# A change to a kernel

A Trainium2 kernel in Tile. Each change is traced through the code before it is run; then its result is given, and at the end why.

## The inputs

From the reference program:

~~~python
D_MODEL = 1024
BATCH = 1
SEQ = 512
DEPTH = 2
D_FF = 2816
EPS = 1e-6
N_EVEN = (DEPTH + 1) // 2
N_ODD = DEPTH // 2
GLA_HEADS = 4
GLA_VAL = D_MODEL // 2
GLA_DV = GLA_VAL // GLA_HEADS
GLA_DK = GLA_DV // 2
GLA_KEY = GLA_HEADS * GLA_DK
GLA_GATE_RANK = 16
GLA_TAU = 16.0
GLA_CHUNK = 64
POOL_WINDOWS = (2, 4, 8, 16)
POOL_GROUPS = 4
POOL_WIDTH = D_MODEL // 2
POOL_GDIM = POOL_WIDTH // POOL_GROUPS
IN0_WIDTH = 2 * GLA_KEY + 2 * GLA_VAL + GLA_GATE_RANK + POOL_WIDTH
NSA_HDIM = 64
NSA_HEADS = D_MODEL // NSA_HDIM
NSA_KV_GROUPS = 2
NSA_HPG = NSA_HEADS // NSA_KV_GROUPS
NSA_KV = NSA_KV_GROUPS * NSA_HDIM
CMP_BLOCK = 32
CMP_STRIDE = 16
CMP_HIDDEN = 256
SLC_BLOCK = 64
SLC_TOP = 16
WINDOW = 512
Q_BLOCK = 128
IN1_WIDTH = NSA_HEADS * NSA_HDIM + 6 * NSA_KV + 3 * NSA_HEADS
NEG = -1e30
FORCE = 1e4
kernel_name = "hybrid_gla_pool_nsa_macaron"
_first_inputs = setup_inputs
~~~

The reference program's inputs, by name, type and shape:

~~~text
x: float32 [1, 512, 1024]
norm_ffn1: float32 [2, 1024]
ffn1_wg: float32 [2, 1024, 2816]
ffn1_wu: float32 [2, 1024, 2816]
ffn1_wd: float32 [2, 2816, 1024]
norm_mix: float32 [2, 1024]
norm_ffn2: float32 [2, 1024]
ffn2_wg: float32 [2, 1024, 2816]
ffn2_wu: float32 [2, 1024, 2816]
ffn2_wd: float32 [2, 2816, 1024]
a_w_in: float32 [1, 1024, 2064]
a_gate_w2: float32 [1, 16, 256]
a_gate_b: float32 [1, 256]
a_gla_norm: float32 [1, 128]
a_pool_w: float32 [1, 4, 128, 128]
a_pool_scale: float32 [1, 512]
a_w_out: float32 [1, 1024, 1024]
c_w_in: float32 [1, 1024, 1840]
c_cmp_pe: float32 [1, 32, 64]
c_cmpk_w1: float32 [1, 2048, 256]
c_cmpk_w2: float32 [1, 256, 64]
c_cmpv_w1: float32 [1, 2048, 256]
c_cmpv_w2: float32 [1, 256, 64]
c_w_out: float32 [1, 1024, 1024]
final_norm: float32 [1024]
~~~

## The kernel

This version passes the check below. Parts that the changes do not touch are left out, as marked.

~~~python
from contextlib import ExitStack
import concourse.bass as bass
import concourse.tile as tile
from concourse import mybir
F32 = mybir.dt.float32
F32R = mybir.dt.float32r
BF = mybir.dt.bfloat16
U32 = mybir.dt.uint32
AF = mybir.ActivationFunctionType
OP = mybir.AluOpType
AX = mybir.AxisListType
PSUM = bass.MemoryType.PSUM
T = 512
# ... lines 14 to 36 stand in the diff
        out.append(((nm,), 1024, True))
    for i in range(4):
        out.append((("v", i), 1024, True))
    for i in (3, 2, 1, 0):
        out.append((("p", i), 1024, True))
    for i in range(4):
        out.append((("gg", i), 1024, True))
# ... lines 44 to 47 left out
    for nm in ("kc", "vc"):
# ... lines 49 to 65 left out
def _build(ctx, tc, nc, a, stages):
    if stages is None:
        stages = ("f0", "m0", "f1", "f2", "m1", "f3", "fin")
    pool = lambda name, bufs=1, **kw: tc.tile_pool(name=name, bufs=bufs, **kw)
    cst = ctx.enter_context(pool("cst"))
    res = ctx.enter_context(pool("res"))
    xp = ctx.enter_context(pool("xp", 8))
    wp = ctx.enter_context(pool("wp", 3))
    npl = ctx.enter_context(pool("npl", 1))
    ctx.enter_context(tc.manual_schedule())
    V, S, P, TE = nc.vector, nc.scalar, nc.gpsimd, nc.tensor
# ... lines 77 to 81 left out
    vec = cst.tile([128, -(-N_VEC // 64) * 64], F32, name="vec")
    ident = cst.tile([128, 128], F32, name="ident")
# ... lines 84 to 86 left out
    zero = cst.tile([128, 64], F32, name="zero")
    V.memset(zero, 0.0)
    V.memset(mhalf, -0.5)
    ones_r = cst.tile([128, 128], F32R, name="ones_r")
    V.tensor_copy(ones_r, ones)
    warm = cst.tile([1, 64], F32, name="warm")[:, 0:1]
    S.activation(warm, ones[0:1, 0:1], AF.Silu)
    units = [u for u in unit_shapes()]
    def used(key):
        if key[0] in ("g", "u", "d"):
            return f"f{key[1]}" in stages
        if key[0] in ("kc", "vc", "ks", "kw", "vsw", "w1", "qq", "co"):
            return "m1" in stages
        return "m0" in stages
    offs, off = [], 0
    for key, n, sp in units:
        offs.append(off)
        off += 128 * n
    sel = [i for i, (key, n, sp) in enumerate(units) if used(key)]
    class Stream:
        def __init__(self):
            self.i = self.nd = self.ncv = 0
            self.pool_lo = False
            self.raw, self.hi, self.lo = {}, {}, {}
        def dma_parts(self, parts):
            key, n, sp = units[sel[0]]
            t = wp.tile([128, 1024], F32, name="wr", bufs=NRAW)
            src = bass.AP(tensor=a["wts"].tensor, offset=a["wts"].offset + offs[sel[0]], ap=[[n, 128], [1, n]])
            self.raw[0] = t
            self.nd = 1
            for c in range(parts):
                c = slice(n * c // parts, n * (c + 1) // parts)
                nc.sync.dma_start(t[:, c], src[:, c])
                yield
        def dma(self, upto):
            while self.nd < min(upto, len(sel)):
                j = self.nd
                if j >= NRAW:
# ... lines 125 to 161 stand in the diff
                self.half(512)
        def next(self, *key):
            j = self.i
            assert units[sel[j]][0] == key, (units[sel[j]][0], key)
            self.i += 1
            self.dma(j + 1)
            self.conv(j + 1)
            return self.hi.pop(j, None), self.lo.pop(j, None), self.raw.pop(j)
        def pump(self, ahead=2):
            self.dma(self.i + ahead)
            self.conv(self.i + ahead)
            self.dma(self.i + 5)
    W = Stream()
    class Norm:
        def __init__(self, gi):
            self.gi = gi
# ... lines 178 to 190 stand in the diff
            else:
                sq = npl.tile([128, T], F32, name="sq", bufs=2)
                S.activation(sq, h[k], AF.Square)
                eng.tensor_tensor(self.ssum, self.ssum, sq, op=OP.add)
            self.n += 1
        def add(self, k):
            self.split(k)
            self.square(k)
        def add_final(self, k, c):
            g = vec[:, self.gi * 8 + k:self.gi * 8 + k + 1]
            if k < KB - 1:
                self.square(k)
                S.activation(h[k], h[k], AF.Copy, scale=g)
                return
            if c.start == 0:
                self.last = npl.tile([128, T], F32, name="sq", bufs=2)
                self.hg = npl.tile([128, T], F32, name="rstd")
            S.activation(self.last[:, c], h[k][:, c], AF.Square)
            if c.stop == T:
                V.tensor_scalar(self.hg, h[k], g, None, op0=OP.mult)
        def finish1(self, ps):
            self.rcol = rms_cols(self.ssum, 1.0 / D, ps)
            self.dg = rms_diag(self.rcol)
# ... lines 214 to 233 stand in the diff
    def rms_rows(dg, ps, pool_, name, bufs):
        TE.matmul(ps, ones_r, dg[0], start=True, stop=False)
        TE.matmul(ps, ones_r, dg[1], start=False, stop=True)
        t = pool_.tile([128, T], F32, name=name, bufs=bufs)
        S.activation(t, ps, AF.Copy)
        return t
    def mm3(out, wh, wl, xh, xl, first, last):
        TE.matmul(out, wh, xh, start=first, stop=False)
        TE.matmul(out, wh, xl, start=False, stop=False)
        TE.matmul(out, wl, xh, start=False, stop=last)
    def proj(out, w, nm, ncol=128, mid=None):
        hi, lo, _ = w
        for k in range(KB):
            if k == 6 and mid:
# ... lines 248 to 322 stand in the diff
            early = c.enter_context(ExitStack())
            se = early.enter_context(pool("m0e", 1, reuse_waits="tile"))
            ps = c.enter_context(pool("m0p", 2, space=PSUM, reuse_waits="tile"))
            cmask = sb.tile([128, 128], F32, name="cmask")
            nc.sync.dma_start(cmask, a["gmask"])
            gw2 = sb.tile([48, 256], F32, name="gw2")
# ... lines 329 to 332 left out
            P.memset(smask, 1.0)
            P.memset(smask[:, 0:T:64], 0.0)
            attT = []
            for i in range(4):
                t = sb.tile([128, T], F32, name=f"attT{i}")
                P.memset(t, 0.0)
                attT.append(t)
            def pj():
                return ps.tile([128, T], F32, name="pj", bufs=2)
            def at():
                return ps.tile([128, T], F32, name="at", bufs=2)
            pgr = ps.tile([128, T], F32, name="po", bufs=3)
            ghl = W.next("gr")[0]
            for k in range(KB):
                TE.matmul(pgr[0:48, :], ghl[:, k * 48:(k + 1) * 48], nm.xh[k], start=k == 0, stop=False,
                          skip_group_check=True)
                TE.matmul(pgr[0:16, :], ghl[:, k * 48:k * 48 + 16], nm.xl[k], start=False, stop=k == KB - 1,
                          skip_group_check=True)
            W.pump()
            nm.finish1(at())
            pk0 = pj()
            proj(pk0, W.next("k0"), nm)
            rstd = nm.finish2(at())
            rcol = nm.rcol
            grT = se.tile([48, T], F32, name="grT")
            V.tensor_mul(grT, pgr[0:48, :], rstd[0:48, :])
            kT, qT = [], []
            def evac(name, p, scale=None):
                t = se.tile([128, T], F32, name=name)
                if scale is None:
                    V.tensor_mul(t, p, rstd)
                else:
                    V.scalar_tensor_tensor(t, p, scale, rstd, op0=OP.mult, op1=OP.mult)
                return t
            kT.append(evac("kT0", pk0))
            W.pump()
            pk1 = pj()
            proj(pk1, W.next("k1"), nm)
            kT.append(evac("kT1", pk1))
            W.pump()
            bT, kend, qdec, kinv, dec = [], [], [], [], []
            zz = []
            for b in range(2):
                pz = at()
                TE.matmul(pz, gw2[:, b * 128:(b + 1) * 128], grT, start=True, stop=True)
                z = sb.tile([128, T], F32, name="w", bufs=5)
                S.activation(z, pz, AF.Identity, bias=vec[:, C_GATEB + b:C_GATEB + b + 1])
                na = sb.tile([128, T], F32, name="w", bufs=5)
                V.scalar_tensor_tensor(na, z, -1.0, z, op0=OP.mult, op1=OP.min)
                S.activation(na, na, AF.Exp)
                zz.append((z, na))
            for b in range(2):
                z, na = zz[b]
                S.activation(na, na, AF.Ln, bias=one_c[:, 0:1])
                V.scalar_tensor_tensor(z, z, 0.0, na, op0=OP.min, op1=OP.subtract)
# ... lines 388 to 398 left out
            for b in range(2):
# ... lines 400 to 403 left out
                e2 = sb.tile([128, T], F32, name="w", bufs=5)
# ... lines 405 to 432 left out
            for i in range(4):
                hi, lo, _ = W.next("v", i)
# ... lines 435 to 459 left out
            sl = c.enter_context(pool("m0l", 1, reuse_waits="tile"))
# ... lines 461 to 469 left out
            sg = {}
            def gproj(i):
# ... lines 472 to 475 left out
                sg[i] = sl.tile([128, T], F32, name="sg", bufs=2)
# ... lines 477 to 480 left out
            def pproj(i):
# ... lines 482 to 485 left out
                src, step = x, 1
                for q in range(i + 1):
                    dst = wsum[2 + i % 2] if q == i else wsum[q % 2]
                    P.tensor_tensor(dst[:, 16:], src[:, 16:], src[:, 16 - step:16 - step + T], op=OP.add)
                    src, step = dst, step * 2
                win[i] = (x, src)
                W.pump()
            def pmean(i):
                x, src = win[i]
                t = sb.tile([128, T], F32, name="w", bufs=5)
                V.scalar_tensor_tensor(t, src[:, 16:], 1.0 / (2 << i), x[:, 16:], op0=OP.mult, op1=OP.subtract)
                t2 = sb.tile([128, 64], F32, name="pd2", bufs=2)[:, 0:16]
# ... lines 498 to 500 left out
                pl = sl.tile([128, T], F32R, name="pl")
# ... lines 502 to 553 left out
                r_ = rms_rows(og[hd][3], ps.tile([128, T], F32, name="pn", bufs=1), sb, "w", 5)
# ... lines 555 to 601 left out
            def out(d, pd, w, ks_):
                hi, lo, _ = w
                for k in ks_:
                    mm3(pd, hi[:, k * 128:(k + 1) * 128], lo[:, k * 128:(k + 1) * 128], mh[k], ml[k], k == 7, k == 3)
# ... lines 606 to 621 left out
    def mixer1(nm, nxt):
        with ExitStack() as c:
            sb = c.enter_context(pool("m1s", 1, reuse_waits="tile"))
# ... lines 625 to 645 left out
            op_ = c.enter_context(pool("m1o", 1, reuse_waits="tile"))
            o = [op_.tile([128, T], F32, name=f"o{m}") for m in range(KB)]
            aq = c.enter_context(pool("m1u", 1, reuse_waits="tile"))
# ... lines 649 to 687 left out
            def values(tb, part, bank=None):
                if part == 0:
                    pvs[tb] = bank or ps.tile([128, T], F32, name="O", bufs=2)
                p = pvs[tb]
                hi, lo, _ = vsw[part]
                for k in range(VPART[part], VPART[part + 1]):
                    c = slice((k - VPART[part]) * 304, (k - VPART[part] + 1) * 304)
                    xh, xl = nm.xh[k][:, tb * 128:(tb + 1) * 128], nm.xl[k][:, tb * 128:(tb + 1) * 128]
                    mm3(p[:, 0:304], xh, xl, hi[:, c], lo[:, c], k == 0, k == KB - 1)
# ... lines 697 to 706 left out
            with ExitStack() as c2:
                s2 = c2.enter_context(pool("m1t", 1, reuse_waits="tile"))
                ps = c2.enter_context(pool("m1p", 2, space=PSUM, reuse_waits="tile"))
# ... lines 710 to 715 left out
                    return ps.tile([128, T], F32, name="pn", bufs=2)
# ... lines 717 to 779 left out
                    u = aq.tile([62, 256], F32, name="gu", bufs=2)
# ... lines 781 to 825 left out
                pk = ps.tile([128, T], F32, name="T", bufs=2)
# ... lines 827 to 860 left out
            ps = c.enter_context(pool("m1q", 1, space=PSUM, reuse_waits="tile"))
            att_ = c.enter_context(ExitStack())
            at_ = att_.enter_context(pool("m1a", 1, reuse_waits="tile"))
# ... lines 864 to 870 left out
                bk = ps.tile([128, T], F32, name="S", bufs=3)
# ... lines 872 to 890 left out
                    St[u] = at_.tile([128, 64], F32, name="st", bufs=3)[:, 0:16]
                    Pt[u] = at_.tile([128, 1280], F32, name="P", bufs=3)
# ... lines 893 to 910 left out
                bk = ps.tile([128, T], F32, name="T", bufs=2)
# ... lines 912 to 951 left out
                    p = ps.tile([128, T], F32, name="S", bufs=3)
# ... lines 953 to 974 left out
                    p = ps.tile([128, T], F32, name="S", bufs=3)
# ... lines 976 to 1079 left out
            sp = c.enter_context(pool("m1x", 1, reuse_waits="tile"))
# ... lines 1081 to 1094 left out
    first = W.dma_parts(4)
# ... lines 1096 to 1103 left out
    nm = Norm(gains[stages[0]])
# ... lines 1105 to 1112 left out
    for i, s in enumerate(stages):
        if s == "fin":
            with ExitStack() as c:
                ps = c.enter_context(pool("zp", 8, space=PSUM, reuse_waits="tile"))
                ob_ = c.enter_context(pool("zo", 1, reuse_waits="tile"))
# ... lines 1118 to 1120 left out
                def sums(x, first):
                    for tb in range(4):
                        TE.matmul(p[:, tb:tb + 1], x[:, tb * 128:(tb + 1) * 128], ones[:, 0:1],
                                  start=first and tb == 0, stop=not first, skip_group_check=True)
# ... lines 1125 to 1135 left out
                var = npl.tile([128, 64], F32, name="var", bufs=2)[:, 0:4]
                V.tensor_scalar(var, p[:, 0:4], 1.0 / D, EPS, op0=OP.mult, op1=OP.add)
                rc = npl.tile([128, 64], F32, name="rc", bufs=2)[:, 0:4]
# ... lines 1139 to 1153 left out
        last = i == len(stages) - 1
        nxt = Norm(gains[stages[i + 1]] if not last else 0)
        sp = last or stages[i + 1] != "fin"
# ... lines 1157 to 1162 left out
        nm = nxt
# ... lines 1164 to 1169 left out
    A = lambda n: np.asarray(i[n])
# ... lines 1171 to 1175 left out
    fs = [sum(PARTS[:p]) for p in range(len(PARTS))]
    wout, cout = A("a_w_out")[0], A("c_w_out")[0]
    w1 = [A("c_cmpk_w1")[0], A("c_cmpv_w1")[0]]
    for key, n, sp in unit_shapes():
# ... lines 1180 to 1189 left out
        elif t in ("q0", "q1", "k0", "k1"):
# ... lines 1191 to 1201 left out
        elif t in ("kc", "vc", "ks", "kw"):
# ... lines 1203 to 1216 left out
    wts = np.concatenate(parts)
# ... lines 1218 to 1224 left out
    rc = np.stack([f(1) / np.minimum(np.arange(16) + 1, 2 << g).astype(f) for g in range(4)]).reshape(1, 64)
    vec = np.concatenate(
        [col(A("norm_ffn1")[0]), col(A("norm_ffn1")[1]), col(A("norm_mix")[0]), col(A("norm_mix")[1]),
         col(A("norm_ffn2")[0]), col(A("norm_ffn2")[1]), col(A("final_norm")),
         col(A("a_gate_b")[0]), col(A("a_gla_norm")[0]), col(A("a_pool_scale")[0]), vany, rowm, pe, w2[0], w2[1],
         np.repeat(rc, 128, 0)], axis=1).astype(f)
# ... lines 1231 to 1237 left out
        hi = (b & np.uint32(0xFFFFF000)).view(f)
# ... lines 1239 to 1241 left out
        hi, lo = split(-slopes[n] * t.astype(f))
        sh, sl = split(np.full(T, slopes[n], f))
# ... lines 1244 to 1274 left out
~~~

## The check

Each version is built for the chip and then run in the instruction-level simulator with its race detector on. The run must end, and the outputs must be finite and agree with the reference within bounds. A version can fail by a data race, a semaphore race, a deadlock, NaN or inf, wrong values, a read of memory that it has not written, or a refusal by the build. The simulator fills memory that was never written with NaN and refuses most reads of bytes that still belong to an earlier tile. Tile gives a tile its slot at its first write; tiles of one tag take their slots in the order in which the code first writes them, while other ready work may be reordered; a deadlock over slots is found when the kernel is built. The race detector takes semaphore waits and drains, with what follows from them, as order. Queue order serves between TensorE's matmuls and transposes, except in the row-tile case below; on another engine it does not order a compute instruction's write after an earlier compute instruction's read, whatever the distance. It also counts as data races, when nothing orders them, two engines on one PSUM bank and 32-partition quadrant, reads included; two matmuls from different row tiles of one tiling mode into one bank and quadrant; and two Pool instructions in which different Q7 cores both read or both write the same 16 partitions, the cores being counted from each operand's start partition. A wait on an engine's compute instruction covers its earlier compute instructions. Most reads of SBUF or PSUM bytes last written under another tensor's name are refused, padding included.

## Change 1, to the kernel above

~~~diff
--- before.py
+++ after.py
@@ -14,23 +14,38 @@
 D = 1024
 F = 2816
 KB = D // 128
-PARTS = (8, 7, 7)
+PARTS = (4, 4, 4, 4, 6)
+PLAIN = 2
+DORD = (0, 4, 1, 5, 2, 6, 3, 7)
 EPS = 1e-6
 C_GATEB, C_GLAN, C_POOLS, C_VANY, C_ROWM, C_PE, C_W2, C_RC = 56, 58, 59, 63, 64, 66, 82, 338
 N_VEC = 402
 NRAW = 3
 VPART = (0, 3, 6, 8)
+def half_step():
+    ev = [(t, 2 * q + e) for q in range(PLAIN) for t in "gu" for e in range(2)]
+    m0, end = 2 * PLAIN, len(PARTS) - 1
+    d = [("d", p, i, 0, PARTS[p]) for p in range(end) for i in DORD]
+    for m in range(m0, 22):
+        x, y = (d.pop(0) if d and m > m0 else None for _ in range(2))
+        if m == m0:
+            ev += [(n, m) for n in (1, 2, 5, 6)]
+        else:
+            ev += [e for e in ((1, m), (2, m), (7, m - 1), (5, m), x, (6, m), (3, m - 1), (4, m - 1), y) if e]
+    ev += [(7, 21), (3, 21), (4, 21)] + [("d", end, i, 0, 4) for i in DORD[:2]]
+    return ev + [("d", end, i, 4 * (n < 2), PARTS[end]) for n, i in enumerate(DORD)]
 def unit_shapes():
     out = []
     def ffn(j):
-        f0 = 0
-        for p, n in enumerate(PARTS):
-            for f in range(f0, f0 + n):
-                out.append((("g", j, f), 1024, True))
-                out.append((("u", j, f), 1024, True))
-            for d in range(KB):
-                out.append((("d", j, p, d), n * 128, True))
-            f0 += n
+        for e in half_step():
+            if e[0] in ("g", "u"):
+                out.append(((e[0], j, e[1]), 1024, True))
+            elif e[0] == 1:
+                q, t = divmod(e[1], 2)
+                for f in (2 * q, 2 * q + 1):
+                    out.append((("gu"[t], j, f), 1024, True))
+            elif e[0] == "d" and e[3] == 0:
+                out.append((("d", j, e[1], e[2]), PARTS[e[1]] * 128, True))
     ffn(0)
     out.append((("gr",), 128, True))
     for nm in ("k0", "k1", "q0", "q1"):
@@ -125,37 +140,46 @@
                     o = j - NRAW
                     if o >= (self.ncv if units[sel[o]][2] else self.i):
                         return
-                key, n, sp = units[sel[j]]
-                t = wp.tile([128, 1024], F32, name="wr", bufs=NRAW)
-                src = bass.AP(tensor=a["wts"].tensor, offset=a["wts"].offset + offs[sel[j]],
-                              ap=[[n, 128], [1, n]])
-                nc.sync.dma_start(t[:, :n], src)
-                self.raw[j] = t
+                self.fetch(j, wp.tile([128, 1024], F32, name="wr", bufs=NRAW))
                 self.nd += 1
+        def fetch(self, j, t):
+            key, n, sp = units[sel[j]]
+            src = bass.AP(tensor=a["wts"].tensor, offset=a["wts"].offset + offs[sel[j]], ap=[[n, 128], [1, n]])
+            nc.sync.dma_start(t[:, :n], src)
+            self.raw[j] = t
         def half(self, c0, w=512):
             j = self.ncv
             if j >= len(sel):
                 return
-            key, n, sp = units[sel[j]]
             if c0 + w >= 1024:
                 self.ncv += 1
-            if sp and c0 < n:
-                if c0 == 0:
-                    self.hi[j] = wp.tile([128, 1024], F32R, name="wh")
-                    self.lo[j] = wp.tile([128, 1024], F32R, name="wl")
-                hi, lo, c = self.hi[j], self.lo[j], slice(c0, min(c0 + w, n))
-                if key[0] == "gr":
-                    q = hi[:, 0:384].rearrange("p (a b) -> p a b", b=48)
-                    r = self.raw[j][:, 0:128].rearrange("p (a b) -> p a b", b=16)
-                    S.activation(q[:, :, 0:16], r, AF.Copy)
-                    S.activation(q[:, :, 16:32], zero[:, None, 0:16].to_broadcast([128, 8, 16]), AF.Copy)
-                    V.tensor_sub(q[:, :, 32:48], r, f32(q[:, :, 0:16]))
-                    return
+            if units[sel[j]][2] and c0 < units[sel[j]][1]:
+                self.half_hi(j, c0, w)
+                self.half_lo(j, c0, w)
+        def half_hi(self, j, c0, w=512):
+            key, n, sp = units[sel[j]]
+            if j not in self.hi:
+                self.hi[j] = wp.tile([128, 1024], F32R, name="wh")
+                self.lo[j] = wp.tile([128, 1024], F32R, name="wl")
+            hi, c = self.hi[j], slice(c0, min(c0 + w, n))
+            if key[0] == "gr":
+                q = hi[:, 0:384].rearrange("p (a b) -> p a b", b=48)
+                r = self.raw[j][:, 0:128].rearrange("p (a b) -> p a b", b=16)
+                S.activation(q[:, :, 0:16], r, AF.Copy)
+                S.activation(q[:, :, 16:32], zero[:, None, 0:16].to_broadcast([128, 8, 16]), AF.Copy)
+            else:
                 S.activation(hi[:, c], self.raw[j][:, c], AF.Copy)
-                if self.pool_lo:
-                    P.tensor_tensor(lo[:, c], self.raw[j][:, c], f32(hi[:, c]), op=OP.subtract)
-                else:
-                    V.tensor_sub(lo[:, c], self.raw[j][:, c], f32(hi[:, c]))
+        def half_lo(self, j, c0, w=512):
+            key, n, sp = units[sel[j]]
+            hi, lo, c = self.hi[j], self.lo[j], slice(c0, min(c0 + w, n))
+            if key[0] == "gr":
+                q = hi[:, 0:384].rearrange("p (a b) -> p a b", b=48)
+                r = self.raw[j][:, 0:128].rearrange("p (a b) -> p a b", b=16)
+                V.tensor_sub(q[:, :, 32:48], r, f32(q[:, :, 0:16]))
+            elif self.pool_lo:
+                P.tensor_tensor(lo[:, c], self.raw[j][:, c], f32(hi[:, c]), op=OP.subtract)
+            else:
+                V.tensor_sub(lo[:, c], self.raw[j][:, c], f32(hi[:, c]))
         def conv(self, upto):
             while self.ncv < min(upto, len(sel)):
                 self.half(0)
@@ -178,13 +202,17 @@
             self.xh, self.xl = [None] * KB, [None] * KB
             self.ssum = npl.tile([128, T], F32, name="ssum")
             self.n = 0
+        def gain(self, k):
+            return vec[:, self.gi * 8 + k:self.gi * 8 + k + 1]
+        def split_hi(self, k):
+            self.xh[k] = xp.tile([128, T], F32R, name="xh")
+            self.xl[k] = xp.tile([128, T], F32R, name="xl")
+            S.activation(self.xh[k], h[k], AF.Copy, scale=self.gain(k))
+        def split_lo(self, k):
+            V.scalar_tensor_tensor(self.xl[k], h[k], self.gain(k), f32(self.xh[k]), op0=OP.mult, op1=OP.subtract)
         def split(self, k):
-            g = vec[:, self.gi * 8 + k:self.gi * 8 + k + 1]
-            xh = xp.tile([128, T], F32R, name="xh")
-            xl = xp.tile([128, T], F32R, name="xl")
-            S.activation(xh, h[k], AF.Copy, scale=g)
-            V.scalar_tensor_tensor(xl, h[k], g, f32(xh), op0=OP.mult, op1=OP.subtract)
-            self.xh[k], self.xl[k] = xh, xl
+            self.split_hi(k)
+            self.split_lo(k)
         def square(self, k, eng=P):
             if self.n == 0:
                 S.activation(self.ssum, h[k], AF.Square)
@@ -214,20 +242,28 @@
         def finish2(self, ps):
             self.rstd = rms_rows(self.dg, ps, npl, "rstd", 1)
             return self.rstd
-    def rms_cols(ssum, scale, ps):
+    def rms_mm(ssum, ps):
         for i in range(4):
             TE.matmul(ps[:, i:i + 1], ssum[:, i * 128:(i + 1) * 128], ones[:, 0:1], start=True, stop=True)
+    def rms_var(scale, ps):
         var = npl.tile([128, 64], F32, name="var", bufs=2)[:, 0:4]
         V.tensor_scalar(var, ps[:, 0:4], scale, EPS, op0=OP.mult, op1=OP.add)
+        return var
+    def rms_pow(var):
         rc = npl.tile([128, 64], F32, name="rc", bufs=2)[:, 0:4]
         P.tensor_tensor(rc, var, mhalf, op=OP.pow)
         return rc
+    def rms_cols(ssum, scale, ps):
+        rms_mm(ssum, ps)
+        return rms_pow(rms_var(scale, ps))
+    def rms_blocks(dg, rc):
+        for i in range(4):
+            V.tensor_scalar(dg[:, i * 128:(i + 1) * 128], ident, rc[:, i:i + 1], None, op0=OP.mult)
     def rms_diag(rc):
         hi = npl.tile([128, T], F32R, name="dgh")
         lo = npl.tile([128, T], F32R, name="dgl")
         dg = npl.tile([128, T], F32, name="sq", bufs=2)
-        for i in range(4):
-            V.tensor_scalar(dg[:, i * 128:(i + 1) * 128], ident, rc[:, i:i + 1], None, op0=OP.mult)
+        rms_blocks(dg, rc)
         S.activation(hi, dg, AF.Copy)
         V.tensor_sub(lo, dg, f32(hi))
         return hi, lo
@@ -248,75 +284,415 @@
                 mid()
             mm3(out, hi[:, k * ncol:(k + 1) * ncol], lo[:, k * ncol:(k + 1) * ncol],
                 nm.xh[k], nm.xl[k], k == 0, k == KB - 1)
+    class Step:
+        def __init__(self, eng, cost, fn, deps, lock):
+            self.eng, self.cost, self.fn, self.lock = eng, cost, fn, lock
+            self.deps = [d for d in deps if d is not None]
+            self.next, self.due = [], None
+    class Buf:
+        def __init__(self, ring, tile_=None):
+            self.ring, self.tile_, self.touch = ring, tile_, []
+            ring.uses.append(self)
+        @property
+        def t(self):
+            if self.tile_ is None:
+                self.tile_ = self.ring.new()
+            return self.tile_
+    class Ring:
+        def __init__(self, n, new):
+            self.n, self.new, self.uses = n, new, []
+    class Plan:
+        HOP = 60
+        def __init__(self):
+            self.steps, self.rings = [], []
+        def ring(self, n, new):
+            self.rings.append(Ring(n, new))
+            return self.rings[-1]
+        def add(self, eng, cost, fn, deps=(), bufs=(), lock=False):
+            s = Step(eng, cost, fn, deps, lock)
+            for b in bufs:
+                b.touch.append(s)
+            self.steps.append(s)
+            return s
+        def order(self):
+            steps = self.steps
+            for r in self.rings:
+                u = [b for b in r.uses if b.touch]
+                for i in range(1, len(u)):
+                    f = u[i].touch[0]
+                    f.deps += [x for x in [u[i - 1].touch[0]] + (u[i - r.n].touch if i >= r.n else []) if x is not f]
+            for i, s in enumerate(steps):
+                s.n, s.deps = i, list(dict.fromkeys(s.deps))
+                for d in s.deps:
+                    d.next.append(s)
+            at = 0
+            for s in steps:
+                if s.eng == "PE":
+                    s.due = at
+                    at += s.cost
+            open_ = {s: len(s.next) for s in steps}
+            todo = [s for s in steps if not s.next]
+            while todo:
+                s = todo.pop()
+                if s.due is None:
+                    s.due = min([n.due - self.HOP for n in s.next] + [at]) - s.cost
+                for d in s.deps:
+                    open_[d] -= 1
+                    if not open_[d]:
+                        todo.append(d)
+            wait = {s: len(s.deps) for s in steps}
+            ready = {s: 0 for s in steps}
+            free = {"PE": 0, "SP": 0, "DVE": 2000, "ACT": 1500, "POOL": 1500}
+            line = {e: [s for s in steps if s.eng == e] for e in free}
+            can = {e: [s for s in line[e] if not wait[s]] for e in ("DVE", "ACT", "POOL")}
+            held = {"DVE": 0, "POOL": 0}
+            out = []
+            while len(out) < len(steps):
+                best = None
+                for e in free:
+                    if e in ("PE", "SP"):
+                        if not line[e] or wait[line[e][0]]:
+                            continue
+                        s = line[e][0]
+                        k = (max(free[e], ready[s]), -1e12)
+                    else:
+                        if not can[e]:
+                            continue
+                        other = held["POOL"] if e == "DVE" else held["DVE"] if e == "POOL" else 0
+                        begin = lambda s: max(free[e], ready[s], other if s.lock or e == "POOL" else 0)
+                        first_ = min(begin(s) for s in can[e])
+                        s = min((s for s in can[e] if max(free[e], ready[s]) <= first_ + 30), key=lambda s: (s.due, s.n))
+                        k = (begin(s), s.due)
+                    if best is None or k < best[0]:
+                        best = (k, s, e)
+                (t, _), s, e = best
+                (can if e in can else line)[e].remove(s)
+                end = t + s.cost
+                free[e] = t + 1900 if e == "SP" else end
+                if s.lock or e == "POOL":
+                    held[e] = end
+                out.append((t, s))
+                for n in s.next:
+                    wait[n] -= 1
+                    ready[n] = max(ready[n], end + (self.HOP if n.eng != e else 0))
+                    if not wait[n] and n.eng in can:
+                        can[n.eng].append(n)
+            return [s for t, s in sorted(out, key=lambda x: (x[0], x[1].n))]
+        def run(self):
+            for s in self.order():
+                s.fn()
     def ffn(j, nm, nxt, split=True, first=False):
         with ExitStack() as c:
-            ap_ = c.enter_context(pool(f"fa{j}", 12, reuse_waits="tile"))
+            ap_ = c.enter_context(pool(f"fa{j}", 6, reuse_waits="tile"))
             wk = c.enter_context(pool(f"fw{j}", 2, reuse_waits="tile"))
-            ps = c.enter_context(pool(f"fp{j}", 2, space=PSUM, reuse_waits="tile"))
-            f0 = 0
-            for p, n in enumerate(PARTS):
-                ah, al = [], []
-                wait = []
-                def gate(pg):
-                    t1 = wk.tile([128, T], F32, name="t1")
-                    V.tensor_mul(t1, pg, nm.rstd)
-                    sg = wk.tile([128, T], F32, name="sg")
-                    S.activation(sg, t1, AF.Silu)
-                    return sg
-                def act(pu, sg):
-                    t2 = wk.tile([128, T], F32, name="t2")
-                    V.tensor_mul(t2, pu, nm.rstd)
-                    av = wk.tile([128, T], F32, name="av")
-                    V.tensor_mul(av, sg, t2)
-                    ahi = ap_.tile([128, T], F32R, name="ahi")
-                    alo = ap_.tile([128, T], F32R, name="alo")
-                    S.activation(ahi, av, AF.Copy)
-                    V.tensor_sub(alo, av, f32(ahi))
-                    ah.append(ahi)
-                    al.append(alo)
-                def norm(step):
-                    pn = ps.tile([128, T], F32, name="pn", bufs=1)
-                    if step:
-                        nm.finish2(pn)
+            fs = c.enter_context(pool(f"fs{j}", 1, reuse_waits="tile"))
+            ps = c.enter_context(pool(f"fp{j}", 3, space=PSUM, reuse_waits="tile"))
+            pl = Plan()
+            A, B = slice(0, 256), slice(256, T)
+            H0, H1 = slice(0, T), slice(T, 2 * T)
+            pe = lambda cost, fn, deps=(), bufs=(): pl.add("PE", cost, fn, deps, bufs)
+            act = lambda n, fn, deps=(), bufs=(): pl.add("ACT", 100 + n, fn, deps, bufs)
+            dve = lambda n, fn, deps=(), bufs=(), lock=False: pl.add("DVE", 155 + n, fn, deps, bufs, lock)
+            gps = lambda fn, deps=(), bufs=(): pl.add("POOL", 1300, fn, deps, bufs)
+            def ring(n, p, name, dt=F32, w=T, count=1):
+                def new():
+                    t = [p.tile([128, w], dt, name=name + "hl"[i] * (count > 1), bufs=n) for i in range(count)]
+                    return t if count > 1 else t[0]
+                return pl.ring(n, new)
+            def pair_ring(n, p, a_, b_, w):
+                return pl.ring(n, lambda: (p.tile([128, w], F32R, name=a_, bufs=n), p.tile([128, w], F32R, name=b_, bufs=n)))
+            Rw = {"wr": ring(NRAW, wp, "wr", w=1024), "wf": ring(1, fs, "wf", w=1024), "wg": ring(2, fs, "wg", w=1024)}
+            Rh = pair_ring(3, wp, "wh", "wl", 1024)
+            Rt = {n: ring(2 if n == "T4" else 1, fs, n) for n in ("T1", "T2", "T3", "T4")}
+            Rs = pair_ring(4, fs, "sh", "sl", T)
+            Rx = ring(4, fs, "xs", F32R, 1536)
+            RU, Rcg, Rcu = ring(2, wk, "U"), ring(4, wk, "cg"), ring(2, wk, "cu")
+            Ra = pair_ring(6, ap_, "ahi", "alo", T)
+            Rxy, Rz, Rpd = ring(3, ps, "xy"), ring(3, ps, "z"), ring(2, ps, "pd")
+            Rq = ring(2, npl, "sq")
+            at = W.i
+            raw, con = {}, {}
+            def load(tag):
+                nonlocal at
+                u = at
+                at += 1
+                if u < W.nd:
+                    assert tag == "wr"
+                    raw[u] = (Buf(Rw[tag], W.raw.get(u)), None)
+                else:
+                    b = Buf(Rw[tag])
+                    raw[u] = (b, pl.add("SP", 3500, lambda: W.fetch(u, b.t), (), (b,)))
+                return u
+            def convert(u):
+                b, ld = raw[u]
+                key, n, sp = units[sel[u]]
+                w = Buf(Rh, (W.hi[u], W.lo[u]) if u < W.ncv else None)
+                ends = []
+                for c in (slice(0, min(n, T)), slice(T, n)):
+                    if c.start >= n:
+                        continue
+                    if u < W.ncv:
+                        ends.append(None)
+                        continue
+                    def hi(c=c):
+                        S.activation(w.t[0][:, c], b.t[:, c], AF.Copy)
+                    def lo(c=c):
+                        V.tensor_sub(w.t[1][:, c], b.t[:, c], f32(w.t[0][:, c]))
+                    m = c.stop - c.start
+                    s = act(m, hi, (ld,), (w, b))
+                    ends.append(dve(m, lo, (s,), (w, b), True))
+                con[u] = (w, ends)
+            st = {}
+            def norm_cols(dep):
+                b, q = Buf(Rpd), Buf(Rq)
+                s = pe(600, lambda: rms_mm(nm.ssum, b.t), (dep,), (b,))
+                s = dve(0, lambda: st.__setitem__("var", rms_var(1.0 / D, b.t)), (s,), (b,))
+                s = gps(lambda: nm.__dict__.__setitem__("rcol", rms_pow(st["var"])), (s,))
+                s = dve(500, lambda: rms_blocks(q.t, nm.rcol), (s,), (q,))
+                def hi():
+                    st["dg"] = (npl.tile([128, T], F32R, name="dgh"), npl.tile([128, T], F32R, name="dgl"))
+                    S.activation(st["dg"][0], q.t, AF.Copy)
+                s1 = act(T, hi, (s,), (q,))
+                s2 = dve(T, lambda: V.tensor_sub(st["dg"][1], q.t, f32(st["dg"][0])), (s1,), (q,), True)
+                st["dgs"] = (s1, s2)
+            def norm_rows():
+                b = Buf(Rpd)
+                def mm():
+                    TE.matmul(b.t, ones_r, st["dg"][0], start=True, stop=False)
+                    TE.matmul(b.t, ones_r, st["dg"][1], start=False, stop=True)
+                s = pe(500, mm, st["dgs"], (b,))
+                def copy():
+                    nm.rstd = npl.tile([128, T], F32, name="rstd")
+                    S.activation(nm.rstd, b.t, AF.Copy)
+                return act(T, copy, (s,), (b,))
+            whole, sg, ah = {}, {}, {}
+            rstd = None
+            def mul(out, x, y, n=T, lock=False):
+                return n, (lambda: V.tensor_mul(out(), x(), y())), lock
+            def plain(t, f):
+                u = load("wr")
+                convert(u)
+                w, ends = con[u]
+                p = Buf(Rz if f % 2 else Rxy)
+                def mm(ks_):
+                    for k in ks_:
+                        mm3(p.t, w.t[0][:, k * 128:(k + 1) * 128], w.t[1][:, k * 128:(k + 1) * 128],
+                            nm.xh[k], nm.xl[k], k == 0, k == KB - 1)
+                pe(2724, lambda: mm(range(4)), (ends[0],), (w, p))
+                whole[t, f] = (p, pe(2724, lambda: mm(range(4, 8)), (ends[1],), (w, p)))
+                return whole[t, f][1]
+            def finish(q, e, c, deps, s):
+                sb_, sdep = s
+                x = dve(T, lambda: V.tensor_mul(c.t, c.t, sb_.t), tuple(deps) + (sdep,), (c, sb_), True)
+                a_ = Buf(Ra)
+                x1 = act(T, lambda: S.activation(a_.t[0], c.t, AF.Copy), (x,), (c, a_))
+                x2 = dve(T, lambda: V.tensor_sub(a_.t[1], c.t, f32(a_.t[0])), (x1,), (c, a_), True)
+                ah[2 * q + e] = (a_, x2)
+            def plain_out(t, f):
+                p, s = whole.pop((t, f))
+                c = Buf(Rcg if t == "g" else Rcu)
+                s = dve(T, lambda: V.tensor_mul(c.t, p.t, nm.rstd), (s, rstd), (p, c))
+                if t == "g":
+                    sg[f] = (c, act(T, lambda: S.activation(c.t, c.t, AF.Silu), (s,), (c,)))
+                else:
+                    finish(f // 2, f % 2, c, (s,), sg.pop(f))
+            xsum, xdif = {}, []
+            def x_sums(k):
+                g0, g1 = nm.gain(k), nm.gain(k + 4)
+                q, t, s = Buf(Rq), Buf(RU), Buf(Rx)
+                s1 = act(256, lambda: S.activation(q.t[:, A], h[k + 4][:, B], AF.Copy, scale=g1), (), (q,))
+                s1 = dve(325, lambda: V.scalar_tensor_tensor(t.t[:, A], h[k][:, B], g0, q.t[:, A], op0=OP.mult, op1=OP.add),
+                         (s1,), (q, t), True)
+                s2 = dve(325, lambda: V.scalar_tensor_tensor(t.t[:, B], h[k][:, A], g0, t.t[:, A], op0=OP.mult,
+                                                             op1=OP.subtract), (s1,), (t,), True)
+                s3 = dve(325, lambda: V.scalar_tensor_tensor(q.t[:, B], h[k + 4][:, A], g1, t.t[:, B], op0=OP.mult,
+                                                             op1=OP.add), (s2,), (q, t), True)
+                s2 = act(T, lambda: S.activation(s.t[:, 0:T], t.t, AF.Copy), (s2,), (t, s))
+                s3 = act(256, lambda: S.activation(s.t[:, T:768], q.t[:, B], AF.Copy), (s3,), (q, s))
+                s2 = dve(T, lambda: V.tensor_sub(s.t[:, 768:768 + T], t.t, f32(s.t[:, 0:T])), (s2,), (t, s), True)
+                s3 = dve(256, lambda: V.tensor_sub(s.t[:, 768 + T:1536], q.t[:, B], f32(s.t[:, T:768])), (s3,), (q, s), True)
+                xsum[k] = (s, s2, s3)
+            def x_dif(k, dep):
+                g, q = nm.gain(k), Buf(Rq)
+                s = dve(256, lambda: V.tensor_sub(q.t[:, A], h[k][:, A], h[k][:, B]), (), (q,), True)
+                s = act(256, lambda: S.activation(nm.xh[k][:, B], q.t[:, A], AF.Copy, scale=g), (s, dep), (q,))
+                xdif.append(dve(325, lambda: V.scalar_tensor_tensor(
+                    nm.xl[k][:, B], q.t[:, A], g, f32(nm.xh[k][:, B]), op0=OP.mult, op1=OP.subtract), (s,), (q,), True))
+            pair = {}
+            uses = {5: "T1", 6: "T2", 7: "T3", 3: "B22", 4: "T4"}
+            def sums(m, r0, r1):
+                (b0, l0), (b1, l1) = r0, r1
+                t = {n: Buf(Rt[n]) for n in ("T1", "T2", "T4", "T3")}
+                def sub(o, x, y, op=OP.subtract):
+                    return lambda: P.tensor_tensor(o.t, x(), y(), op=op)
+                s1 = gps(sub(t["T1"], lambda: b1.t[:, H0], lambda: b0.t[:, H0]), (l0, l1), (t["T1"], b0, b1))
+                s2 = gps(sub(t["T2"], lambda: t["T1"].t, lambda: b1.t[:, H1]), (s1, l1), (t["T2"], t["T1"], b1))
+                s4 = gps(sub(t["T4"], lambda: b0.t[:, H1], lambda: t["T2"].t, OP.add), (s2, l0), (t["T4"], t["T2"], b0))
+                s3 = gps(sub(t["T3"], lambda: b1.t[:, H1], lambda: b1.t[:, H0]), (l1,), (t["T3"], b1))
+                s = {"T1": s1, "T2": s2, "T3": s3, "T4": s4}
+                return {n: (t[n], s[n]) for n in t}
+            def operand(n, m):
+                name = uses[n]
+                if name == "B22":
+                    b, dep = pair[m]["r1"]
+                    src = lambda: b.t[:, H1]
+                else:
+                    b, dep = pair[m]["t"][name]
+                    src = lambda: b.t
+                w = Buf(Rs)
+                s = act(T, lambda: S.activation(w.t[0], src(), AF.Copy), (dep,), (w, b))
+                return w, dve(T, lambda: V.tensor_sub(w.t[1], src(), f32(w.t[0])), (s,), (w, b), True)
+            def product(n, m):
+                u = m % 2
+                if n == 1:
+                    u0, u1 = load("wf" if u else "wr"), load("wg")
+                    convert(u0)
+                    pair[m] = {"w": con[u0], "r1": raw[u1], "t": sums(m, raw[u0], raw[u1]), "xy": Buf(Rxy)}
+                p = pair[m]
+                if n == 5:
+                    p["z"] = Buf(Rz)
+                xy, z = p["xy"], p.get("z")
+                if n in (1, 2):
+                    w, dep = p["w"][0], [p["w"][1][n - 1]]
+                    ws = lambda: [x[:, (n - 1) * T:n * T] for x in w.t]
+                else:
+                    w, dep = operand(n, m)
+                    dep, ws = [dep], lambda: w.t
+                dep += {5: [x[1] for x in xsum.values()], 3: [x[2] for x in xsum.values()], 7: xdif}.get(n, [])
+                dep += [p[x] for x in {6: ("e2", "e2c"), 7: ("e6",), 4: ("e7",), 3: ("e7c",)}.get(n, ())]
+                acc = z if n in (5, 3) else xy
+                def mm():
+                    o, q, r = {1: (0, A, 0), 2: (4, A, 0), 7: (0, B, 0), 4: (4, B, 0), 5: (0, slice(0, 256), 1),
+                               6: (0, slice(256, 512), 1), 3: (0, slice(512, 768), 1)}[n]
+                    out, (hi, lo) = acc.t[:, B if n == 2 else A], ws()
+                    for k in range(4):
+                        if r:
+                            s = xsum[k][0].t
+                            xh, xl = s[:, 0:768], s[:, 768:1536]
+                        else:
+                            xh, xl = nm.xh[k + o], nm.xl[k + o]
+                        wh, wl = hi[:, k * 128:(k + 1) * 128], lo[:, k * 128:(k + 1) * 128]
+                        start = k == 0 and n in (1, 5)
+                        TE.matmul(out, wh, xh[:, q], start=start, stop=False, skip_group_check=True)
+                        TE.matmul(out, wh, xl[:, q], start=False, stop=False, skip_group_check=True)
+                        TE.matmul(out, wl, xh[:, q], start=False, stop=k == 3, skip_group_check=True)
+                done = p[n] = pe(1440, mm, dep, (w, acc))
+                if n == 2:
+                    U = p["U"] = Buf(RU)
+                    p["c"] = c0, c1 = [Buf(Rcu if u else Rcg) for _ in range(2)]
+                    p["e2"] = act(256, lambda: S.activation(U.t[:, B], xy.t[:, A], AF.Copy), (done,), (xy, U))
+                    p["e2c"] = dve(256, lambda: V.tensor_add(c0.t[:, A], xy.t[:, B], U.t[:, B]), (p["e2"],), (xy, U, c0))
+                    return
+                if n in (1, 5):
+                    return
+                U, (c0, c1) = p["U"], p["c"]
+                if n == 6:
+                    p["e6"] = act(256, lambda: S.activation(U.t[:, A], xy.t[:, A], AF.Copy), (done,), (xy, U))
+                elif n == 7:
+                    p["e7"] = act(256, lambda: S.activation(U.t[:, B], xy.t[:, A], AF.Copy), (done, p["e2c"]), (xy, U))
+                    p["e7c"] = dve(256, lambda: V.tensor_add(c1.t[:, B], z.t[:, A], U.t[:, B]), (p["e7"], p[5]), (z, U, c1))
+                elif n == 3:
+                    p["e3"] = dve(256, lambda: V.tensor_add(c1.t[:, A], z.t[:, A], U.t[:, A]), (done, p["e6"]), (z, U, c1))
+                else:
+                    x1 = dve(256, lambda: V.tensor_mul(c0.t[:, A], c0.t[:, A], nm.rstd[:, A]), (p["e2c"], rstd), (c0,), True)
+                    y = dve(T, lambda: V.tensor_mul(c1.t, c1.t, nm.rstd), (p["e3"], p["e7c"], rstd), (c1,), True)
+                    x2 = dve(256, lambda: V.tensor_mul(c0.t[:, B], xy.t[:, A], nm.rstd[:, B]), (done, rstd), (xy, c0))
+                    if not u:
+                        sg[m] = [(c0, act(T, lambda: S.activation(c0.t, c0.t, AF.Silu), (x1, x2), (c0,))),
+                                 (c1, act(T, lambda: S.activation(c1.t, c1.t, AF.Silu), (y,), (c1,)))]
                     else:
-                        nm.finish1(pn)
-                f1 = 1 if first else 0
-                for f in range(f0, f0 + n):
-                    pg = ps.tile([128, T], F32, name="pg")
-                    proj(pg, W.next("g", j, f), nm)
-                    if f == f1:
-                        norm(0)
-                    W.pump()
-                    sg = gate(pg) if f > f1 else None
-                    pu = ps.tile([128, T], F32, name="pu")
-                    proj(pu, W.next("u", j, f), nm, mid=(lambda: norm(1)) if f == f1 else None)
-                    wait.append((pg, pu, sg))
-                    if f < f1:
-                        W.pump()
-                        for k in range(4, KB):
-                            nm.square(k, V)
-                        continue
-                    for n_, (g_, u_, s_) in enumerate(wait):
-                        s_ = s_ or gate(g_)
-                        if n_ == 0:
-                            W.pump()
-                        act(u_, s_)
-                    wait = []
-                f0 += n
-                for d in range(KB):
-                    pd = ps.tile([128, T], F32, name="pd")
-                    hi, lo, _ = W.next("d", j, p, d)
-                    for k in range(n):
-                        mm3(pd, hi[:, k * 128:(k + 1) * 128], lo[:, k * 128:(k + 1) * 128],
-                            ah[k], al[k], k == 0, k == n - 1)
-                    fin = p == len(PARTS) - 1 and not split
-                    for c in ((slice(0, 256), slice(256, T)) if fin and d == KB - 1 else (slice(0, T),)):
-                        V.scalar_tensor_tensor(h[d][:, c], pd[:, c], 0.5, h[d][:, c], op0=OP.mult, op1=OP.add)
-                        if fin:
-                            nxt.add_final(d, c)
-                    if p == len(PARTS) - 1 and split:
-                        nxt.add(d)
-                    W.pump()
+                        s = sg.pop(m - 1)
+                        finish(m // 2, 0, c0, (x1, x2), s[0])
+                        finish(m // 2, 1, c1, (y,), s[1])
+            pds = {}
+            last = len(PARTS) - 1
+            def down(p, d, k0, k1):
+                f0, n = sum(PARTS[:p]), PARTS[p]
+                if k0 == 0:
+                    u = load("wr")
+                    convert(u)
+                    pds[d] = (Buf(Rpd), con[u])
+                b, (w, ends) = pds[d]
+                def mm():
+                    for k in range(k0, k1):
+                        mm3(b.t, w.t[0][:, k * 128:(k + 1) * 128], w.t[1][:, k * 128:(k + 1) * 128], ah[f0 + k][0].t[0],
+                            ah[f0 + k][0].t[1], k == 0, k == n - 1)
+                s = pe(681 * (k1 - k0), mm, [*ends] + [ah[f0 + k][1] for k in range(k0, k1)],
+                       [w, b] + [ah[f0 + k][0] for k in range(k0, k1)])
+                if k1 < n:
+                    return
+                end, fin = p == last, p == last and not split
+                def out(c):
+                    return lambda: V.scalar_tensor_tensor(h[d][:, c], b.t[:, c], 0.5, h[d][:, c], op0=OP.mult, op1=OP.add)
+                if fin and d == KB - 1:
+                    for c in (A, B):
+                        s1 = dve(256, out(c), (s,), (b,))
+                        act(256, lambda c=c: nxt.add_final(d, c), (s1,))
+                    return
+                s = dve(T, out(slice(0, T)), (s,), (b,))
+                if not end:
+                    return
+                if not fin:
+                    s1 = act(T, lambda: nxt.split_hi(d), (s,))
+                    dve(T + 60, lambda: nxt.split_lo(d), (s1,), (), True)
+                square(nxt, d, s)
+                if fin:
+                    act(T, lambda: S.activation(h[d], h[d], AF.Copy, scale=nxt.gain(d)), (s,))
+            sums_of = {}
+            def square(x, k, dep, eng=None):
+                dep = (dep, sums_of.get(x))
+                if x.n + sums_of.get((x, "n"), 0) == 0:
+                    sums_of[x] = act(T, lambda: S.activation(x.ssum, h[k], AF.Square), dep)
+                else:
+                    q = Buf(Rq)
+                    s = act(T, lambda: S.activation(q.t, h[k], AF.Square), dep[:1], (q,))
+                    fn = lambda: (eng or P).tensor_tensor(x.ssum, x.ssum, q.t, op=OP.add)
+                    sums_of[x] = dve(T, fn, (s, dep[1]), (q,), True) if eng else gps(fn, (s, dep[1]), (q,))
+                sums_of[x, "n"] = sums_of.get((x, "n"), 0) + 1
+            np_, todo = 0, []
+            if first:
+                for k in range(4, KB):
+                    square(nm, k, None, V)
+            for e in half_step():
+                if e[0] == "d":
+                    down(*e[1:])
+                elif e[0] not in ("g", "u"):
+                    product(*e)
+                else:
+                    done = plain(*e)
+                    np_ += 1
+                    todo.append(e)
+                    if np_ == 2 + first:
+                        norm_cols(sums_of.get(nm))
+                    elif np_ == 3 + first:
+                        rstd = norm_rows()
+                    if np_ <= 4:
+                        x_sums(np_ - 1)
+                    if rstd:
+                        for x in todo:
+                            plain_out(*x)
+                        todo = []
+                    if np_ == 4 * PLAIN:
+                        for k in range(4):
+                            x_dif(k, done)
+            end = at
+            for u in range(end, min(end + NRAW, len(sel))):
+                load("wr")
+            for u in range(end, min(end + 2, len(sel))):
+                w = Buf(Rh)
+                for c0 in (0, T):
+                    if c0 < units[sel[u]][1]:
+                        b, ld = raw[u]
+                        def hi(u=u, c0=c0, w=w):
+                            W.hi[u], W.lo[u] = w.t
+                            W.half_hi(u, c0)
+                        s = act(T, hi, (ld,), (b, w))
+                        dve(T, lambda u=u, c0=c0: W.half_lo(u, c0), (s,), (b, w), True)
+            pl.run()
+            for d in (W.raw, W.hi, W.lo):
+                for u in [u for u in d if u < end]:
+                    del d[u]
+            W.i, W.nd, W.ncv = end, at, min(end + 2, len(sel))
     def mixer0(nm, nxt):
         with ExitStack() as c:
             sb = c.enter_context(pool("m0s", 1, reuse_waits="tile"))
~~~

### Trace

1. Diff, in order.
   - Constants: PARTS becomes (4,4,4,4,6), and PLAIN, DORD and `half_step` are new. `unit_shapes` lists weights in the new order.
   - Stream: `fetch`, `half_hi` and `half_lo` are split out (tags wr, wh, wl).
   - Norm: `gain`, `split_hi` and `split_lo` are split out (xh, xl). `rms_cols` and `rms_diag` are split into parts (var, rc, sq, dgh, dgl).
   - New `Step`, `Buf`, `Ring` and `Plan`: a Python list scheduler that fixes the emission order.
   - `ffn` is rewritten. Pools: fa 6 bufs; fs with wf, wg, T1-T4, sh/sl, xs; wk with U, cg, cu. PSUM: xy 3, z 3, pd 2.

2. PSUM space: 3+3+2 = 8 banks of 2 KiB, exactly the eight that exist. The other PSUM pools belong to other stages.

3. SBUF space, in bytes per partition.
   - fa: 6·2·2048 = 24576.
   - fs: wf 4096, wg 8192, T1-T3 6144, T4 4096, sh/sl 16384, xs 4·6144 = 24576; sum 63488.
   - wk: (2+4+2)·2048 = 16384.
   - wp: 3·3·4096 = 36864. xp: 8·2·2048 = 32768. h: 16384.
   - npl: 2048·6 + 1024 = 13312.
   - The cst tiles are vec 1792, ident, ones and ones_r 1536, and three of 256, together 4096.
   - Total about 207,900, against about 208 KiB. It fits by about 5 KB as far as the printed lines show; some cst lines are left out.

4. Unit order. With PLAIN = 2, `ev` starts g0 g1 u0 u1 g2 g3 u2 u3, eight plain units. Then m = 4..21 each take units 2q and 2q+1 of g (even m) or u (odd m), which is what the `e[0] == 1` branch lists. Per m the loads are w and r1, then the down unit x, then y. `d` holds 4·8 = 32 entries for 17 values of m, 34 slots; the two empty slots become None and are filtered. The last part has i = DORD[0] and DORD[1] first with k 0..4, then k 4..6. The indices agree.

5. PSUM accumulation: does a start flag destroy a live sum? Product 1 starts xy[:, A]. Product 2 writes xy[:, B] with start False, where the bits were just cleared, so it overwrites. As the Trainium skill's PSUM page says, start clears the bits of the whole bank, and B holds nothing live then. Products 6, 7 and 4 add to A, each after the dependency (`e2`, `e6`, `e7`) that copies the previous sum. z takes 5 with start, then 3 after `e7c`. The arithmetic closes, with e3 reading z and U[:, A].

6. Does the emission order respect producers? `order` gives a consumer `ready` of at least the end of its producer, and costs are positive, so sorting on t keeps the explicit dependencies in order. They hold.

7. Ring dependencies. The line is `f = u[i].touch[0]` followed by `f.deps += ...u[i - r.n].touch`. Only the first touch of a buffer waits for the slot's previous user. Does every other touch follow from the first? For T1-T4, q and t, the chains do. T3 with one slot makes s3(m+1) wait for the later-added operand 7(m), but operand 7(m) does not depend on it, so no cycle.

8. The exception is `convert`. For n = 1024 it loops over (0,512) and (512,1024), and each trip does `s = act(m, hi, (ld,), (w, b))`. The second-half act depends on `ld` alone; nothing ties it to the first half. Its function evaluates `w.t`, which calls `ring.new()` and so allocates wh/wl, and it writes wh. Can it come out before the previous occupant's matmuls?

9. Run for a first stage with `first` true, units 0 and 1 converted or convertible at once. Each plain unit costs PE 5448.
   - PE line: u0, u1, u2, cols, u3, rows, u4, ... since `norm_cols` comes at np_ == 3 and `norm_rows` at np_ == 4.
   - Load 3 ends near 3500, so act2(3) goes at about 3560. act1(3) waits for u0's matmuls, about 5508.
   - act1(4) waits for u1's matmuls, about 10956; its lo ends about 12300. The wr ring of 3 then allows load 7, ending about 15860. act2(7) is ready at about 15920.
   - cols cannot start before 3·5448 = 16344. Then PE 600, DVE 155, POOL 1300, DVE 655 and four hops put the dgh copy on ACT at about 19300.

10. Would the scheduler prefer other ACT work over act2(7)? It takes the smallest `due` among steps ready now. The x_sums copies serve product 5, whose due is later than unit 7's. The dgh copy is not ready. So act2(7) precedes dgh on the ACT queue by about 3 us of model time.

11. Consequence in the kernel. wh has 3 slots and its tiles are first written in the order 0..7, through act2(5) and act2(6). Tile 7's first write therefore needs tiles 0..4 all released, tile 4 included. Tile 4's readers are matmul u4, queued on PE after rows. rows reads `st["dg"]`, written by the ACT copy queued after act2(7). The circle is: ACT act2(7) waits for PE u4, behind PE rows, waiting for ACT dgh, behind act2(7). ScalarE's queue is strict FIFO by the Trainium skill's PSUM page, so dgh cannot overtake, and `tc.manual_schedule()` suggests that the written order is kept.

12. Does it hinge on `first`? Without it the PE line is u0, u1, cols, u2, rows, u3. act2(6) is ready at about 10.4 us, once load 6 follows act1(3) and its lo. dgh comes after 2·5448 plus about 2.9 us, near 13.8 us. act2(6) needs u3, which is behind rows. The same circle appears one unit earlier.

13. Milder cases: act2(3), act2(4) and act2(5) only stall ACT until u0, u1 and u2 finish, and those need no later ACT work. Down units with n = 512 have one chunk, so they are safe.

14. Operand legality: the Pool subtractions use SBUF only (wf, wg, T tiles). PSUM reads are by ACT and DVE, with one PSUM input each: c0 adds xy and U, c1 adds z and U. wr tiles are written through n before reads. Bank sharing between engines is ordered by Tile.

15. Weighing. Values, space and PSUM flags close. The unguarded second-half conversion gives a slot wait circular with the norm's dgh copy in the first half-step, whatever `first` is. What remains uncertain is whether manual scheduling lets the build move ready ACT work past it. The forecast is a deadlock found at build.

Verdict before the run: it deadlocks (chance of passing: 36 in 100).

### Result

The version deadlocked.

~~~text
DeadlockException: Deadlock detected!
Tile wr_3677 (needed by I-3678, InstDMACopy from kernel.py::148) is waiting for a slot of tag 'wr' (without tag= or offset=, a tile's tag is its name) of pool 'wp' (bufs=3); all of that tag's slots are held by wr_3475, wr_3520, wr_3560.
Tile wh_3602 (needed by I-3604, InstActivation from kernel.py::438) is waiting for a slot of tag 'wh' (without tag= or offset=, a tile's tag is its name) of pool 'wp' (bufs=3); all of that tag's slots are held by wh_3477, wh_3522, wh_3562.
If the tiles on a line above must be live at the same time, raise bufs= for their tag or give some of them another tag.
  line 1646, in kernel: with tile.TileContext(nc) as tc:
~~~

## Trying a fix

Step 8 found this fault: the second-half activation of `convert` opens a wh tile early. The message shows it: wh_3602, needed by I-3604, finds 'wh' held by wh_3477, wh_3522, wh_3562; wr_3677 waits likewise on 'wr'. The closing block over `(0, T)` slips alike, so `order` should bind every touch.

~~~diff
--- before.py
+++ after.py
@@ -319,4 +319,7 @@
             for r in self.rings:
                 u = [b for b in r.uses if b.touch]
+                for b in u:
+                    for x in b.touch[1:]:
+                        x.deps.append(b.touch[0])
                 for i in range(1, len(u)):
                     f = u[i].touch[0]
~~~

Each later touch of a buffer now follows its first touch, which already waits for every touch of the slot's previous user. So a ring tile is opened only after its slot's readers have been emitted, and queue waits point backwards. No cycle arises: whatever needs the second half also needs the first. The xs copies gain a harmless order. What remains is a fault hidden so far: SBUF space in left-out lines, or a value or race error in the large rewrite. Chance of passing: 72 in 100.

The patched version passed the check.

The pass confirms that binding later touches to the first removes the deadlock; it was not run on a chip. The patch cures the fault, and the same loop covers the closing block, a part that no run tested alone. It gives up converting a second half ahead of the first, and orders the `xs` copies, whose four slots need none. The pass shows that no cycle arose, but the reason given, "whatever needs the second half also needs the first", is false: before the patch the second half's `lo` step listed only its own activation, `(s,)`.

## Why change 1 failed

A tile takes its slot at its first write, and that write waits for the slot's earlier readers. If a reader depends on work queued behind the write on the write's own engine, and `tc.manual_schedule()` keeps that engine's written order, neither can move. Emitting every step that may make the write after those readers excludes such a circle. That rule is the builder's slot wait, set against the plan's own dependency code. Before the change, `half(0)` and `half(512)` were written one after the other, and the code's order stood; `order` replaced it with an order taken from `deps`.

On a chip. The build stops while the instructions are being ordered, so no program exists and nothing reaches a chip.

The trace in hindsight. The forecast was right, and step 8 decided it. The example around it is misdated, because loads chain through `u[i - 1].touch[0]`, each costing 3500. Step 9, "load 7, ending about 15860": even from the trace's own load 3 at 3500, load 7 ends no earlier than 17500. Step 12, "ready at about 10.4 us, once load 6": load 6 ends no earlier than 14000, after the dgh copy at 13846, so "one unit earlier" does not follow, and neither does "whatever `first` is" in step 15. Steps 9 to 12 rest on the stream's starting state, left out; the message does not name the dgh copy or unit 7. Step 8 is also wrong to call `convert` the only exception: the loop at the end of `ffn` has steps of the same shape. Step 13 clears only the down units with n = 512; those of the last part have n = 768, so `convert` gives them two chunks and the same fault. Step 14's list of Pool inputs omits the `wr` tiles, which `load("wf" if u else "wr")` gives for even m; they are in SBUF too, so its conclusion stands. The patched version's pass settles steps 2 and 3 on space, and the values.

To carry over. When a hand-written planner reorders steps over rotating tiles, check that every step able to make the first write, not only the first listed, depends on the release of the slot's earlier user, or at least that this release needs neither the write nor anything queued behind the write or behind work that depends on it.
